# A change to a kernel

A Trainium2 kernel in Tile for eight cores. Each change is traced through the code before it is run; then its result is given, and at the end why.

## The inputs

From the reference program:

~~~python
D_MODEL = 2048
BATCH = 1
SEQ = 256
DEPTH = 2
CHUNK = 64
EPS = 1e-6
NEG_INF = -1e30
RET_HEADS = 8
RET_DK = D_MODEL // 16
RET_DV = D_MODEL // 16
RET_QK = RET_HEADS * RET_DK
RET_WIDTH = RET_HEADS * RET_DV
ROPE_BASE = 10000.0
POOL_WIDTH = D_MODEL - RET_WIDTH
POOL_WINDOWS = (2, 4, 8, 16)
POOL_GROUPS = len(POOL_WINDOWS)
POOL_GROUP_DIM = POOL_WIDTH // POOL_GROUPS
ATTN_HEADS = 32
KV_HEADS = 4
HEAD_DIM = D_MODEL // ATTN_HEADS
WINDOW = 128
WINDOW_CHUNKS = WINDOW // CHUNK
D_FF = 4 * D_MODEL
EVEN_IN = 2 * RET_QK + 2 * RET_WIDTH + POOL_WIDTH
ODD_IN = (ATTN_HEADS + 2 * KV_HEADS) * HEAD_DIM
N_EVEN = (DEPTH + 1) // 2
N_ODD = DEPTH // 2
kernel_name = "hybrid_retention_pool_swa_trunk"
_drawn_inputs = setup_float32
def setup_float32(seed: int = 0) -> dict:
    key = jax.random.key(0)
    ks = jax.random.split(key, 16)
    f32 = jnp.float32
    nrm = lambda k, shape, scale: (jax.random.normal(k, shape, f32) * scale)
    return {
        "x": nrm(ks[0], (BATCH, SEQ, D_MODEL), 1.0),
        "mix_norm": 1.0 + nrm(ks[1], (DEPTH, D_MODEL), 0.05),
        "mlp_norm": 1.0 + nrm(ks[2], (DEPTH, D_MODEL), 0.05),
        "w1": nrm(ks[3], (DEPTH, D_MODEL, D_FF), D_MODEL ** -0.5),
        "w2": nrm(ks[4], (DEPTH, D_FF, D_MODEL), D_FF ** -0.5),
        "rp_w_in": nrm(ks[5], (N_EVEN, D_MODEL, EVEN_IN), D_MODEL ** -0.5),
        "pool_w": nrm(ks[6], (N_EVEN, POOL_GROUPS, POOL_GROUP_DIM, POOL_GROUP_DIM), POOL_GROUP_DIM ** -0.5),
        "pool_scale": 1.0 + nrm(ks[7], (N_EVEN, POOL_WIDTH), 0.1),
        "rp_w_out": nrm(ks[8], (N_EVEN, D_MODEL, D_MODEL), D_MODEL ** -0.5),
        "attn_w_qkv": nrm(ks[9], (N_ODD, D_MODEL, ODD_IN), D_MODEL ** -0.5),
        "attn_b_qkv": nrm(ks[10], (N_ODD, ODD_IN), 0.02),
        "attn_sinks": nrm(ks[11], (N_ODD, ATTN_HEADS), 0.5),
        "attn_w_o": nrm(ks[12], (N_ODD, D_MODEL, D_MODEL), D_MODEL ** -0.5),
        "attn_b_o": nrm(ks[13], (N_ODD, D_MODEL), 0.02),
        "final_norm": 1.0 + nrm(ks[14], (D_MODEL,), 0.05),
    }
def setup_float32(seed=0):
    import zlib
    import numpy as np
    out = dict(_drawn_inputs(seed))
    spreads = {}
    factors = {'attn_b_qkv': 5.333, 'attn_sinks': 8.0, 'attn_b_o': 4.639}
    for name, (base, spread) in spreads.items():
        noise = np.random.default_rng([zlib.crc32(name.encode()), seed]).standard_normal(out[name].shape)
        drawn = base * np.exp(spread * noise) if base else spread * noise
        out[name] = __import__('jax').numpy.asarray(drawn.astype(out[name].dtype))
    for name, factor in factors.items():
        out[name] = (out[name] * factor).astype(out[name].dtype)
    return out
def setup_inputs():
    return {k: jnp.asarray(v).astype(jnp.bfloat16) for k, v in setup_float32(0).items()}
~~~

## The kernel

This version passes the check below.

~~~python
import numpy as np
import ml_dtypes
from concourse import bass, mybir
from concourse.replica_groups import PhysicalAddress, get_dma_mask_from_physical, logical_to_physical_core_id
BF, F32 = mybir.dt.bfloat16, mybir.dt.float32
ALU, ACTF = mybir.AluOpType, mybir.ActivationFunctionType
AX = mybir.AxisListType
PE = mybir.EngineType.PE
G8 = [list(range(8))]
EPS = 1e-6
A8 = ("core_a", "core_b", "hbm")
H8 = ("hbm", "core_a", "core_b")
def input_shard_spec():
    return {
        "x": (None, None, "hbm"),
        "mix_norm": (None, "hbm"),
        "rp_w_in": (None, "hbm", None),
        "w1": (None, None, A8),
        "w2": (None, A8, None),
        "rp_w_out": (None, None, H8),
        "attn_w_o": (None, None, H8),
        "pool_w": (None, ("core_a", "core_b"), None, "hbm"),
        "pool_scale": (None, A8),
        "mlp_norm": (None, H8),
        "final_norm": (H8,),
        "attn_b_o": (None, H8),
        "attn_sinks": (None, A8),
    }
def _tables():
    per = np.zeros((8, 128, 5, 128), np.float64)
    j = np.arange(128)
    for r in range(8):
        g = 1.0 - 2.0 ** (-5.0 - r)
        same = (j[:, None] // 64) <= (j[None, :] // 64)
        per[r, :, 0] = np.where(same, g ** np.abs(j[:, None] - j[None, :]), 0.0) * 128 ** -0.5
        per[r, :, 1] = g ** (128.0 + j[None, :] - j[:, None]) * 128 ** -0.5
        w = (2, 4, 8, 16)[r // 2]
        s, t = np.arange(256)[:, None], np.arange(256)[None, :]
        pm = np.where((s <= t) & (s > t - w), 1.0 / np.minimum(t + 1, w), 0.0) - (s == t)
        per[r, :, 2] = pm[:128, :128]
        per[r, :, 3] = pm[:128, 128:]
        per[r, :, 4] = pm[128:, 128:]
    half = 64
    inv = 10000.0 ** (-np.arange(half) / half)
    ang = np.arange(256)[None, :] * inv[:, None]
    cos = np.concatenate([np.cos(ang), np.cos(ang)], 0)
    sin = np.concatenate([-np.sin(ang), np.sin(ang)], 0)
    com = np.concatenate([np.eye(128), cos, sin], 1)
    return per.astype(ml_dtypes.bfloat16), com.astype(ml_dtypes.bfloat16)
def kernel(tc, ins, outs):
    nc = tc.nc
    out = outs[0]
    per_np, com_np = _tables()
    per_d, com_d = nc.inline_tensor(per_np, "percore_tab"), nc.inline_tensor(com_np, "common_tab")
    pid = nc.sync.partition_id()
    kv, ka, kp = [e.partition_id() % 2 for e in (nc.vector, nc.scalar, nc.tensor)]
    V, S, T, P = nc.vector, nc.scalar, nc.tensor, nc.gpsimd
    with (
        tc.sbuf_pool(name="wt", bufs=1) as wt,
        tc.sbuf_pool(name="sb", bufs=1) as sb,
        tc.psum_pool(name="ps", bufs=1) as ps,
    ):
        def acc():
            return ps.tile([128, 512], F32, name="acc", bufs=5)
        def sm():
            return ps.tile([128, 512], F32, name="sm", bufs=3)
        chain, pend, ev = [], [], [None]
        def sync_dep(a, b, why):
            tc.add_manual_dep(
                a.ins, b.ins.name,
                mybir.DependencyInfo(mybir.DependencyClass.Sync, mybir.DependencyReason.DATA),
                reason=why,
            )
        def load(dst, src, paced=True):
            pend.append((dst, src, paced))
        def flush(n, after=None, small=False):
            first = True
            while pend and (n > 0 or small and not pend[0][2]):
                dst, src, paced = pend.pop(0)
                d = nc.sync.dma_start(out=dst, in_=src)
                if paced:
                    if len(chain) >= 3:
                        sync_dep(d, chain[-3], "pace the weight stream")
                    if after is not None and first:
                        sync_dep(d, after, "let the exchange go first")
                    first = False
                    chain.append(d)
                    n -= 1
        early = wt.tile([128, 4096], BF, name="shared8k_b")
        xin = early[:, 0:2048].rearrange("p (h c) -> p h c", h=2)
        scr = early[:, 2048:4096].bitcast(F32)
        SX = wt.tile([128, 4096], BF, name="Wq")
        com = sb.tile([128, 128 + 512], BF, name="com")
        per = sb.tile([128, 5, 128], BF, name="per")
        vec1 = sb.tile([8, 128], BF, name="vec1")
        vec2 = sb.tile([16, 128], BF, name="vec2")
        bkv_bc = sb.tile([128, 2, 64], BF, name="bkv_bc")
        sk_bc = sb.tile([128, 4], BF, name="sk_bc")
        fg_bc = sb.tile([128, 256], BF, name="fg_bc")
        bo_bc = sb.tile([128, 256], BF, name="bo_bc")
        Win = wt.tile([128, 5, 8, 256], BF, name="shared24k")
        wi = ins["rp_w_in"][0].rearrange("(k p) n -> p k n", p=128)
        load(com[:, 0:128], com_d[:, 0:128], False)
        load(vec1[:], ins["mix_norm"][0].rearrange("(k p) -> k p", p=128), False)
        for h in range(2):
            load(xin[:, h], ins["x"][0, 128 * h:128 * h + 128, :], False)
        half = pid // 2
        for c in (0, 1, 2, 4, 3):
            load(Win[:, c], wi[:, :, bass.ds(1024 * c + half * 256, 256)])
            if c == 4:
                load(com[:, 128:640], com_d[:, 128:640], False)
        load(per[:], per_d[bass.ds(pid, 1)].rearrange("o p a b -> (o p) a b"), False)
        Wpl = wt.tile([128, 2, 128], BF, name="Wpl")
        load(Wpl[:], ins["pool_w"][0, 0].rearrange("(c p) n -> p c n", p=128), False)
        xs = sb.tile([128, 2, 256], BF, name="xs")
        load(xs[:], ins["x"][0, :, bass.ds(half * 256, 256)].rearrange("(h p) c -> p h c", p=128), False)
        load(vec2[0:1], ins["pool_scale"][:, :], False)
        two = lambda ap: ap.rearrange("(m p) -> m p", p=128)
        load(vec2[1:5], ins["mlp_norm"].rearrange("l (m p) -> (l m) p", p=128), False)
        load(vec2[5:7], two(ins["mix_norm"][1, bass.ds(half * 256, 256)]), False)
        load(vec2[7:9], two(ins["attn_b_qkv"][0, bass.ds(pid * 256, 256)]), False)
        Wo0 = wt.tile([128, 16, 256], BF, name="shared8k")
        for c in range(2):
            load(Wo0[:, 8 * c:8 * c + 8], ins["rp_w_out"][0].rearrange("(k p) n -> p k n", p=128)[:, 8 * c:8 * c + 8])
        def load_w1(l, name):
            W = wt.tile([128, 16, 1024], BF, name=name)
            src = ins["w1"][l].rearrange("(k p) n -> p k n", p=128)
            for c in range(4):
                for b in range(2):
                    load(W[:, 8 * b:8 * b + 8, 256 * c:256 * c + 256], src[:, 8 * b:8 * b + 8, 256 * c:256 * c + 256])
            return W
        W1a = load_w1(0, "W1a")
        W2a = wt.tile([128, 8, 2048], BF, name="W2a")
        w2src = [ins["w2"][l].rearrange("(k p) n -> p k n", p=128) for l in range(2)]
        for c in range(8):
            load(W2a[:, c], w2src[0][:, c])
        Wq = wt.tile([128, 16, 256], BF, name="Wq")
        Wkv = wt.tile([128, 2, 16, 64], BF, name="Wkv")
        wq = ins["attn_w_qkv"][0].rearrange("(k p) n -> p k n", p=128)
        load(Wkv[:, 0], wq[:, :, bass.ds(2048 + (pid // 2) * 64, 64)])
        load(Wkv[:, 1], wq[:, :, bass.ds(2304 + (pid // 2) * 64, 64)])
        load(bkv_bc[:, 0], ins["attn_b_qkv"][:, bass.ds(2048 + (pid // 2) * 64, 64)].partition_broadcast(128).rearrange("q o n -> q (o n)"), False)
        load(bkv_bc[:, 1], ins["attn_b_qkv"][:, bass.ds(2304 + (pid // 2) * 64, 64)].partition_broadcast(128).rearrange("q o n -> q (o n)"), False)
        for c in range(2):
            load(Wq[:, 8 * c:8 * c + 8], wq[:, 8 * c:8 * c + 8, bass.ds(pid * 256, 256)])
        load(sk_bc[:], ins["attn_sinks"][:, :].partition_broadcast(128).rearrange("q o n -> q (o n)"), False)
        load(fg_bc[:], ins["final_norm"][:].partition_broadcast(128), False)
        load(bo_bc[:], ins["attn_b_o"][:, :].partition_broadcast(128).rearrange("q o n -> q (o n)"), False)
        Wo1 = wt.tile([128, 16, 256], BF, name="shared8k")
        for c in range(2):
            load(Wo1[:, 8 * c:8 * c + 8], ins["attn_w_o"][0].rearrange("(k p) n -> p k n", p=128)[:, 8 * c:8 * c + 8])
        W1b = load_w1(1, "W1b")
        W2b0 = wt.tile([128, 6, 2048], BF, name="shared24k")
        W2b1 = wt.tile([128, 2, 2048], BF, name="shared8k_b")
        for c in range(8):
            load(W2b0[:, c] if c < 6 else W2b1[:, c - 6], w2src[1][:, c])
        W2 = [lambda k: W2a[:, k], lambda k: W2b0[:, k] if k < 6 else W2b1[:, k - 6]]
        W1 = [W1a, W1b]
        ident = com[:, 0:128]
        cosT, sinT = com[:, 128:384], com[:, 384:640]
        ident_f = sb.tile([128, 128], F32, name="ident_f")
        ones_f = sb.tile([128, 128], F32, name="ones_f")
        ones_b = sb.tile([128, 64], BF, name="ones_b")
        neg = sb.tile([128, 64], BF, name="neg")
        sq_tab = sb.tile([128, 1], F32, name="sq_tab")
        mhalf = sb.tile([128, 1], F32, name="mhalf")
        gain0 = sb.tile([128, 16], F32, name="gain0")
        col = sb.tile([128, 16], F32, name="col")
        skf = sb.tile([128, 4], F32, name="skf")
        kw = [sb.tile([128, 192], BF, name=f"kw{h}") for h in range(2)]
        vs = [sb.tile([128, 64], BF, name=f"vs{h}") for h in range(2)]
        vn = [sb.tile([128, 64], BF, name=f"vn{h}") for h in range(2)]
        EXf = [sb.tile([128, 8, 130], F32, name=f"EX{h}") for h in range(2)]
        EX = [t[:].bitcast(BF) for t in EXf]
        LB = [sb.tile([128, 2048], BF, name=f"LB{h}") for h in range(2)]
        CAT = [t[:].rearrange("p (r a t) -> p r a t", r=8, a=2) for t in LB]
        YR = [[t[:].rearrange("p (s r t) -> p s r t", s=2, r=8)[:, s] for s in range(2)] for t in LB]
        RX = sb.tile([128, 1540], BF, name="RX")
        xres = [sb.tile([128, 256], F32, name=f"xres{h}") for h in range(2)]
        n_sems = 33
        nsem = [0]
        with tc.collective(
            replica_groups=G8,
            shared_outs=[t[:] for t in EXf] + [t[:] for t in LB] + [RX[:]],
            sems=n_sems,
        ) as cc:
            def bcast(dst, src, **kw):
                s = cc.sems[nsem[0]]
                nsem[0] += 1
                inc = cc.remote_dma_broadcast_einops(dst, src, remote_sem=s, **kw)
                cc.wait_inc(s, inc, acquire=[dst])
            def pair_send(pieces):
                slots = []
                for _ in pieces:
                    slots.append(cc.sems[nsem[0]])
                    nsem[0] += 1
                for arm in tc.SwitchCoreId([mybir.EngineType.Pool], n=128):
                    phys = logical_to_physical_core_id(arm.logical ^ 1, arm.node_id_4)
                    to = PhysicalAddress.from_phys(phys, node_id=arm.node_id_4)
                    mask = get_dma_mask_from_physical(arm.pa.phys, phys)
                    for (lo, hi), sl in zip(pieces, slots):
                        cc.remote_dma(RX[:, lo:hi], SX[:, lo:hi], remote_sem=sl, pid=to.pnc, routing_id=to.rid, dma_engine_mask=mask)
                for (lo, hi), sl in zip(pieces, slots):
                    cc.wait_inc(sl, 16, acquire=[RX[:, lo:hi]])
            def adv(g, n=None):
                k = 0
                while n is None or k < n:
                    try:
                        next(g)
                    except StopIteration:
                        return False
                    k += 1
                return True
            def xk(h, k):
                b = k // 2
                return EX[h][:, 2 * (b % 4) + b // 4, 2 + (k % 2) * 128:130 + (k % 2) * 128]
            def x0(h, k):
                return EX[h][:, k // 2, (k % 2) * 128:(k % 2) * 128 + 128]
            def power(dst, src):
                P.tensor_tensor(dst, src, mhalf[:], ALU.pow)
            def stats(ss):
                st = sb.tile([128, 4], F32, name="st", bufs=4)
                V.tensor_scalar(st[:, 3:4], ss, 1.0 / 2048, EPS, ALU.mult, ALU.add)
                V.reciprocal(st[:, 0:1], st[:, 3:4])
                return st
            def stats_rstd(st):
                power(st[:, 1:2], st[:, 3:4])
            def stats_ag(h):
                ss = sb.tile([128, 1], F32, name="ss", bufs=2)
                V.tensor_reduce(ss[:], EXf[h][:, :, 0:130:129], axis=AX.XY, op=ALU.add)
                return stats(ss[:])
            pxs = [None, None]
            def send_prep(h, s):
                if s == 0:
                    pxs[h] = sb.tile([128, 130], F32, name="px", bufs=2)
                sq = sb.tile([128, 128], BF, name="sq", bufs=2)
                S.activation(sq[:], xres[h][:, 128 * s:128 * s + 128], ACTF.Square, accum_out=pxs[h][:, 129 * s:129 * s + 1])
            def send_T(h, s, g0, act=True):
                p = sm()
                T.transpose(p[:, 0:128], xres[h][:, 128 * s:128 * s + 128], ident_f[:])
                dst = pxs[h][:].bitcast(BF)[:, 2 + 128 * s:130 + 128 * s]
                g = col[:, g0 + s:g0 + s + 1]
                if s == 0 and act:
                    S.activation(dst, p[:, 0:128], ACTF.Copy, scale=g)
                else:
                    ev[0] = V.tensor_scalar(dst, p[:, 0:128], g, None, ALU.mult)
            def send_go(h, s=None):
                f = slice(0, 130) if s is None else slice(65 * s, 65 * s + 65)
                bcast(EXf[h][:, :, f], pxs[h][:, f], repeat="R p f -> S p R f")
            def send_piece(h, s, g0):
                send_T(h, s, g0, False)
                send_go(h, s)
            def warm(n, w=512, p=None):
                p = sm() if p is None else p
                for _ in range(n):
                    T.matmul(p[:, 0:w], ident, com[:, 128:640] if w == 512 else ident, start=True, stop=True)
            QK, VV, PG = 0, 512, 772
            def head():
                V.memset(ones_f[:], 1.0)
                V.memset(ones_b[:], 1.0)
                V.memset(neg[:], -1e30)
                P.memset(mhalf[:], -0.5)
                P.memset(vs[0][0:64], 0.0)
                p = sm()
                T.transpose(p[:, 0:4].bitcast(BF), vec1[:], ident[0:8, 0:8])
                V.tensor_copy(gain0[:, 0:8], p[:, 0:4].bitcast(BF))
                V.tensor_copy(ident_f[:], ident)
            st0 = [None, None]
            def xT(h):
                p = acc()
                pb = p[:].bitcast(BF)
                for i in range(8):
                    T.transpose(pb[:, 128 * i:128 * i + 128], xin[:, h, 128 * i:128 * i + 128], ident)
                n = 2 + h
                V.tensor_tensor(
                    EX[h][:, 0:n, 0:256].rearrange("p a (b t) -> p a b t", b=2),
                    pb[:, 0:256 * n].rearrange("p (a b t) -> p a b t", a=n, b=2),
                    gain0[:, 0:2 * n].rearrange("p (a b) -> p a b", a=n).unsqueeze(3).broadcast_to([128, n, 2, 128]),
                    ALU.mult,
                )
                for i in range(2 * n, 8):
                    S.activation(x0(h, i), pb[:, 128 * i:128 * i + 128], ACTF.Copy, scale=gain0[:, i:i + 1])
            def ss_col(t, h):
                return t[:, VV + 256 + 2 * h:VV + 258 + 2 * h].bitcast(F32)
            def xsq(h):
                junk = sb.tile([128, 8, 128], BF, name="ys", bufs=2)
                S.activation(junk[:].rearrange("p a t -> p (a t)"), xin[:, h], ACTF.Square, accum_out=ss_col(SX, h))
            def xstats():
                for h in range(2):
                    ss = sb.tile([128, 1], F32, name="ss", bufs=2)
                    V.tensor_tensor(ss[:], ss_col(SX, h), ss_col(RX, h), ALU.add)
                    st0[h] = stats(ss[:])
                    stats_rstd(st0[h])
            def xstats_half(h):
                V.tensor_scalar(st0[h][:, 2:3], st0[h][:, 1:2], 0.5, None, ALU.mult)
            def cols():
                p = sm()
                pb = p[:, 0:16].bitcast(BF)
                T.transpose(pb[:, 0:9], vec2[0:9], ident[0:9, 0:9])
                V.tensor_copy(col[:, 0:9], pb[:, 0:9])
            qkp, vp, pgp = [None, None], [None], [None, None]
            kr, vv, pp, rts = [None, None], [None, None], [None, None], [None, None]
            def head_ds(k, own):
                return bass.ds(k * 128 if own else 128 - k * 128, 128)
            def part(p, c, n, k, own):
                return p[:, c:c + 256 * n].rearrange("p (n m) -> p n m", n=n)[:, :, head_ds(k, own)]
            def m0_qk(h, s):
                if s == 0:
                    qkp[h] = acc()
                for m in range(2):
                    for k in range(8):
                        c = 256 * s + 128 * m
                        T.matmul(qkp[h][:, c:c + 128], Win[:, s, k, 128 * m:128 * m + 128], x0(h, k),
                                 start=(s + m + k == 0), stop=(k == 7), skip_group_check=True)
                if s == 1:
                    S.copy(SX[:, QK + 256 * h:QK + 256 * h + 256].rearrange("p (s t) -> p s t", s=2), part(qkp[h], 0, 2, ka, False))
            def m0_v(h):
                if h == 0:
                    vp[0] = acc()
                p = vp[0]
                for k in range(8):
                    T.matmul(p[:, 256 * h:256 * h + 256], x0(h, k), Win[:, 2, k],
                             start=(h + k == 0), stop=(k == 7), skip_group_check=True)
                if h == 1:
                    ev[0] = S.copy(SX[:, VV:VV + 256].rearrange("p (h t) -> p h t", h=2), part(p, 0, 2, ka, False))
            def m0_p(h):
                p = pgp[h] = acc()
                for k in range(8):
                    T.matmul(p[:, 0:256], x0(h, k), Win[:, 4, k], start=(k == 0), stop=(k == 7), skip_group_check=True)
            def m0_g(h):
                p = pgp[h]
                for k in range(8):
                    T.matmul(p[:, 256:512], x0(h, k), Win[:, 3, k], start=False, stop=(k == 7), skip_group_check=True)
                c = PG + 384 * h
                S.copy(SX[:, c:c + 256], p[:, 0:256])
                ev[0] = S.copy(SX[:, c + 256:c + 384], part(p, 256, 1, ka, False)[:, 0])
            def plus(dst, c, n=128):
                T.matmul(dst, ident, RX[:, c:c + n], start=False, stop=True, skip_group_check=True)
            def qk_sum(h):
                for s in range(2):
                    plus(part(qkp[h], 256 * s, 1, kp, True)[:, 0], QK + 256 * h + 128 * s)
            def m0_rope(h):
                z = part(qkp[h], 0, 2, kv, True)
                a = sb.tile([128, 2, 128], F32, name="f3", bufs=1)
                b = scr[:, 256 * h:256 * h + 256].rearrange("p (s t) -> p s t", s=2)
                tk = slice(128 * h, 128 * h + 128)
                c = cosT[:, tk].unsqueeze(1).broadcast_to([128, 2, 128])
                V.tensor_tensor(a[:], z, c, ALU.mult)
                for lo, hi in ((0, 64), (64, 0)):
                    V.tensor_tensor(
                        b[lo:lo + 64], z[hi:hi + 64],
                        sinT[lo:lo + 64, tk].unsqueeze(1).broadcast_to([64, 2, 128]), ALU.mult)
                r = sb.tile([128, 2, 128], BF, name="qkr", bufs=2)
                V.tensor_tensor(r[:], a[:], b, ALU.add)
                kr[h] = r
            def m0_vsum():
                for h in range(2):
                    plus(part(vp[0], 256 * h, 1, kp, True)[:, 0], VV + 128 * h)
                v = sb.tile([128, 2, 128], BF, name="v0", bufs=1)
                S.copy(v[:], part(vp[0], 0, 2, ka, True))
                vv[0], vv[1] = v[:, 0], v[:, 1]
            def m0_pg(h):
                c = PG + 384 * h
                p = pgp[h]
                plus(part(p, 256, 1, kp, True)[:, 0], c + 256)
                plus(p[:, 0:256], c, 256)
                g = part(p, 256, 1, ka, True)[:, 0]
                pt = sb.tile([128, 256], BF, name="pt", bufs=2)
                S.activation(pt[:], p[:, 0:256], ACTF.Copy, scale=st0[h][:, 1:2])
                pp[h] = pt
                th = sb.tile([128, 128], F32, name="th", bufs=2)
                S.activation(th[:], g, ACTF.Tanh, scale=st0[h][:, 2:3])
                ths[h] = th
            def m0_gate(h):
                gt = sb.tile([128, 128], F32, name="gt", bufs=2)
                V.scalar_tensor_tensor(gt[:], ths[h][:], 1.0, part(pgp[h], 256, 1, kv, True)[:, 0], ALU.add, ALU.mult)
                rt = sb.tile([128, 128], BF, name="rt", bufs=2)
                V.tensor_tensor(rt[:], ons[h][:], gt[:], ALU.mult)
                rts[h] = rt
            avo, mvs, ths = [None, None], [None, None], [None, None]
            cps, ons, dTs = [None, None], [None, None], [None, None]
            def m0_score(h):
                srcs = [(0, 0)] if h == 0 else [(0, 1), (1, 0)]
                p = sm()
                for n, (j, blk) in enumerate(srcs):
                    T.matmul(p[:, 128 * n:128 * n + 128], kr[j][:, 1], kr[h][:, 0], start=True, stop=True)
                sT = []
                for n, (j, blk) in enumerate(srcs):
                    s = sb.tile([128, 128], BF, name="sT", bufs=3)
                    V.scalar_tensor_tensor(s[:], p[:, 128 * n:128 * n + 128], st0[j][:, 0:1], per[:, blk], ALU.mult, ALU.mult)
                    sT.append((s, j))
                return sT
            def m0_av(h, sT):
                st = st0[h]
                o = sm()
                avo[h] = o
                for n, (s, j) in enumerate(sT):
                    T.matmul(o[:, 0:128], s[:], vv[j], start=(n == 0), stop=(n == len(sT) - 1))
                bs = sb.tile([128, 8], F32, name="bs", bufs=2)
                mv = sb.tile([128, 4], F32, name="mv", bufs=2)
                V.bn_stats(bs[:, 0:6], o[:, 0:128])
                V.bn_aggr(mv[:, 0:2], bs[:, 0:6])
                V.tensor_scalar(mv[:, 2:3], mv[:, 1:2], st[:, 0:1], EPS, ALU.mult, ALU.add)
                power(mv[:, 3:4], mv[:, 2:3])
                mvs[h] = mv
            def m0_norm(h):
                st, mv, o = st0[h], mvs[h], avo[h]
                V.tensor_scalar(mv[:, 2:3], mv[:, 3:4], st[:, 0:1], 0.5, ALU.mult, ALU.mult)
                on = sb.tile([128, 128], F32, name="on", bufs=2)
                V.scalar_tensor_tensor(mv[:, 3:4], mv[:, 0:1], -1.0, mv[:, 2:3], ALU.mult, ALU.mult)
                S.activation(on[:], o[:, 0:128], ACTF.Identity, scale=mv[:, 2:3], bias=mv[:, 3:4])
                ons[h] = on
            def m0_diff(h):
                d = sm()
                psrc = [(0, 0)] if h == 0 else [(0, 1), (1, 2)]
                for c in range(2):
                    for n, (j, blk) in enumerate(psrc):
                        T.matmul(d[:, 128 * c:128 * c + 128], pp[j][:, 128 * c:128 * c + 128], per[:, 2 + blk],
                                 start=(n == 0), stop=(n == len(psrc) - 1))
                dT = sb.tile([128, 2, 128], BF, name="dT", bufs=2)
                S.copy(dT[:], d[:, 0:256].rearrange("p (c t) -> p c t", c=2))
                dTs[h] = dT
            def m0_y(h):
                y = sm()
                for c in range(2):
                    T.matmul(y[:, 0:128], Wpl[:, c], dTs[h][:, c], start=(c == 0), stop=(c == 1))
                S.activation(cps[h][:, 1], y[:, 0:128], ACTF.Copy, scale=col[:, 0:1])
            def m0_fin(h):
                cps[h] = sb.tile([128, 2, 128], BF, name="cp", bufs=2)
                t = sm()
                tb = t[:, 0:64].bitcast(BF)
                T.transpose(tb, rts[h][:], ident)
                ev[0] = V.tensor_copy(cps[h][:, 0], tb)
            def m0_go(h):
                bcast(CAT[h], cps[h][:], repeat="R p a t -> S p R a t")
            def out_proj(h, W, kidx, first):
                p = acc()
                for R in range(8):
                    for s in range(2):
                        T.matmul(p[:, 0:256], CAT[h][:, R, s], W[:, kidx(R, s)],
                                 start=(R == 0 and s == 0), stop=(R == 7 and s == 1))
                    if R % 2:
                        yield
                for s in range(2):
                    c = slice(128 * s, 128 * s + 128)
                    V.tensor_tensor(xres[h][:, c], p[:, c], xs[:, h, c] if first else xres[h][:, c], ALU.add)
                    send_prep(h, s)
            def out_send(h, W, kidx, first, g0):
                for c in range(2):
                    p = acc()
                    cs = slice(128 * c, 128 * c + 128)
                    for R in range(8):
                        for s in range(2):
                            T.matmul(p[:, 0:128], CAT[h][:, R, s], W[:, kidx(R, s), cs],
                                     start=(R == 0 and s == 0), stop=(R == 7 and s == 1))
                        if c == 1 and R == 3:
                            send_piece(h, 0, g0)
                    V.tensor_tensor(xres[h][:, cs], p[:, 0:128], xs[:, h, cs] if first else xres[h][:, cs], ALU.add)
                    send_prep(h, c)
            uT = [None, None]
            mst = [None, None]
            def mlp_up(h, l, early=False):
                u = sb.tile([128, 8, 128], BF, name="uT", bufs=2)
                uT[h] = u
                for g in range(4):
                    p = acc()
                    if early and g == 0:
                        for s in range(2):
                            for f in range(2):
                                for k in range(s, 16, 2):
                                    T.matmul(p[:, 128 * f:128 * f + 128], W1[l][:, k, 128 * f:128 * f + 128], xk(h, k),
                                             start=(s + f + k == 0), stop=(k == 15), skip_group_check=True)
                                if s + f < 2:
                                    yield
                    for f in range(0 if early and g == 0 else 2):
                        ff = 2 * g + f
                        for k in range(16):
                            T.matmul(p[:, 128 * f:128 * f + 128], W1[l][:, k, 128 * ff:128 * ff + 128], xk(h, k),
                                     start=(k == 0), stop=(k == 15))
                            if k == 7:
                                yield
                        if f == 0:
                            yield
                    r = sb.tile([128, 256], BF, name="relu", bufs=2)
                    S.activation(r[:], p[:, 0:256], ACTF.Relu)
                    rv = r[:].rearrange("p (a t) -> p a t", a=2)
                    V.tensor_tensor(u[:, 2 * g:2 * g + 2], rv, rv, ALU.mult)
                    if g == 0:
                        mst[h] = stats_ag(h)
                    yield
            def w2v(l, k, s, g):
                return W2[l](k).rearrange("p (h j s c) -> p s j h c", h=2, j=4, s=2)[:, s, 2 * g:2 * g + 2]
            def evac(ys, g, p, act=False, by=None):
                src, dst = p[:].rearrange("p (a t) -> p a t", a=4), ys[:, 4 * g:4 * g + 4]
                if g == 0 or act:
                    ev[0] = S.copy(dst, src) if by is None else S.activation(dst, src, ACTF.Copy, scale=by)
                else:
                    ev[0] = V.tensor_copy(dst, src) if by is None else V.tensor_scalar(dst, src, by, None, ALU.mult)
            def pair_mm(h, l, s, pt):
                for k in range(8):
                    for g in range(2):
                        T.matmul(pt[g][:], uT[h][:, k], w2v(l, k, s, g), start=(k == 0), stop=(k == 7))
                    if k < 7:
                        yield
            def down(h, l, act=False):
                by = mst[h][:, 0:1] if l else None
                for s in range(2):
                    ys = sb.tile([128, 8, 128], BF, name="ys", bufs=2)
                    if not act:
                        pt = [acc(), acc()]
                        yield from pair_mm(h, l, s, pt)
                        for g in range(2):
                            evac(ys, g, pt[g], by=by)
                    else:
                        for g in range(2):
                            p = acc()
                            for k in range(8):
                                T.matmul(p[:], uT[h][:, k], w2v(l, k, s, g), start=(k == 0), stop=(k == 7))
                                if k in (1, 3, 5):
                                    yield
                            evac(ys, g, p, True, by)
                            if g == 0:
                                yield
                    bcast(YR[h][s], ys[:], rearrange="R p S t -> S p R t")
                    yield
            def down_k(h, l):
                pt = [[acc() for g in range(2)] for s in range(2)]
                for k in range(8):
                    for s in range(2):
                        for g in range(2):
                            T.matmul(pt[s][g][:], uT[h][:, k], w2v(l, k, s, g), start=(k == 0), stop=(k == 7))
                    if k < 7:
                        yield
                for s in range(2):
                    ys = sb.tile([128, 8, 128], BF, name="ys", bufs=2)
                    for g in range(2):
                        evac(ys, g, pt[s][g])
                    bcast(YR[h][s], ys[:], rearrange="R p S t -> S p R t")
                yield
            def mlp_acc(h, c, yr, pe):
                n = c.stop - c.start
                if pe:
                    y = sm()[:, 0:n]
                    for R in range(8):
                        T.matmul(y, ident, yr[:, R], start=(R == 0), stop=(R == 7))
                else:
                    y = sb.tile([128, n], F32, name="ysum", bufs=2)[:]
                    V.tensor_reduce(y, yr.rearrange("p r t -> p t r"), axis=AX.X, op=ALU.add)
                V.scalar_tensor_tensor(xres[h][:, c], y, mst[h][:, 0:1], xres[h][:, c], ALU.mult, ALU.add)
            def mlp_sum(h, s, pe=False):
                mlp_acc(h, slice(128 * s, 128 * s + 128), YR[h][s], pe)
                send_prep(h, s)
            qs = [None, None]
            def mix1_in(h):
                st = stats_ag(h)
                stats_rstd(st)
                dg = sb.tile([128, 128], F32, name="dg", bufs=2)
                V.tensor_scalar(dg[:], ident, st[:, 1:2], None, ALU.mult)
                pv, pm = acc(), [acc(), acc()]
                q = sb.tile([128, 2, 128], BF, name="q1", bufs=2)
                qs[h] = q
                for s in range(2):
                    for k in range(s, 16, 2):
                        T.matmul(pv[:, 0:128].rearrange("p (a t) -> p a t", a=2), xk(h, k), Wkv[:, :, k], start=(k == 0), stop=(k == 15))
                    for m in range(2):
                        for k in range(s, 16, 2):
                            T.matmul(pm[m][:, 0:128], Wq[:, k, 128 * m:128 * m + 128], xk(h, k), start=(k == 0), stop=(k == 15))
                        if s == 1 and m == 0:
                            rp = sm()
                            T.matmul(rp[:, 0:128], ones_f[:], dg[:], start=True, stop=True)
                    if s == 0:
                        yield
                rb = sb.tile([128, 128], F32, name="rb", bufs=2)
                S.copy(rb[:], rp[:, 0:128])
                kk = sb.tile([128, 2, 64], BF, name="kk", bufs=2)
                V.scalar_tensor_tensor(kk[:], pv[:, 0:64].unsqueeze(1).broadcast_to([128, 2, 64]), st[:, 1:2],
                                       bkv_bc[:, 0].unsqueeze(1).broadcast_to([128, 2, 64]), ALU.mult, ALU.add)
                kT = sm()[:, 0:64].bitcast(BF)
                T.transpose(kT, kk[:].rearrange("p a t -> p (a t)"), ident)
                S.copy(kw[h][:, 64:192], kT)
                if h == 0:
                    P.tensor_copy(kw[1][:, 0:64], kw[0][:, 128:192])
                for m in range(2):
                    z = sb.tile([128, 128], F32, name="z1", bufs=2)
                    V.tensor_tensor(z[:], pm[m][:, 0:128], rb[:], ALU.mult)
                    V.tensor_scalar(q[:, m], z[:], col[:, 7 + m:8 + m], None, ALU.add)
                V.scalar_tensor_tensor(vn[h][:], pv[:, 64:128], st[:, 1:2], bkv_bc[:, 1], ALU.mult, ALU.add)
                S.copy(vs[h][64:128], vn[h][0:64])
                if h == 0:
                    S.copy(vs[1][0:64], vn[0][64:128])
                yield
                V.tensor_tensor(xres[h][:], xres[h][:], bo_bc[:], ALU.add)
            def mix1_core(h):
                q = qs[h]
                sp = [sm(), sm()]
                for par in range(2):
                    for t in range(2):
                        for c in range(2):
                            pb = 64 * par
                            if h == 0 and c == 0:
                                T.matmul(sp[par][0:64, 128 * t:128 * t + 64], ones_b[pb:pb + 64], neg[pb:pb + 64], start=True, stop=True)
                                T.matmul(sp[par][0:64, 128 * t + 64:128 * t + 128], q[pb:pb + 64, t, 0:64],
                                         kw[h][pb:pb + 64, 64:128], start=True, stop=True)
                                continue
                            T.matmul(sp[par][64 * c:64 * c + 64, 128 * t:128 * t + 128], q[pb:pb + 64, t, 64 * c:64 * c + 64],
                                     kw[h][pb:pb + 64, 64 * c:64 * c + 128], start=True, stop=True)
                sv = [sp[par][:, 0:256].rearrange("p (t k) -> p t k", t=2) for par in range(2)]
                mx = sb.tile([128, 2, 2], F32, name="mx", bufs=1)
                nsk = skf[:].rearrange("p (a t) -> p a t", a=2)
                nm = sb.tile([128, 2, 2], F32, name="nm", bufs=1)
                sd = sb.tile([128, 2, 2], F32, name="sd", bufs=1)
                e = sb.tile([128, 2, 2, 128], BF, name="e1", bufs=1)
                den = sb.tile([128, 2, 2], F32, name="den", bufs=1)
                es = sb.tile([128, 2, 2], F32, name="es", bufs=1)
                for par in range(2):
                    V.tensor_reduce(mx[:, par], sv[par], axis=AX.X, op=ALU.max)
                    V.scalar_tensor_tensor(nm[:, par], mx[:, par], -0.125, nsk[:, par], ALU.mult, ALU.min)
                    V.tensor_tensor(sd[:, par], nm[:, par], nsk[:, par], ALU.subtract)
                for par in range(2):
                    for t in range(2):
                        S.activation(e[:, par, t], sv[par][:, t], ACTF.Exp, scale=0.125, bias=nm[:, par, t:t + 1],
                                     accum_out=den[:, par, t:t + 1])
                    S.activation(es[:, par], sd[:, par], ACTF.Exp)
                for par in range(2):
                    V.tensor_tensor(den[:, par], den[:, par], es[:, par], ALU.add)
                    V.reciprocal(den[:, par], den[:, par])
                    for t in range(2):
                        V.tensor_scalar(e[:, par, t], e[:, par, t], den[:, par, t:t + 1], None, ALU.mult)
                yield
                pt = sm()
                ptb = pt[:, 0:256].bitcast(BF).rearrange("p (a t i) -> p a t i", a=2, t=2)
                for par in range(2):
                    for t in range(2):
                        T.transpose(ptb[:, par, t], e[:, par, t], ident)
                    if par == 0:
                        yield
                pT = sb.tile([128, 2, 2, 128], BF, name="pT", bufs=1)
                V.tensor_copy(pT[:, 0], ptb[:, 0])
                S.copy(pT[:, 1], ptb[:, 1])
                yield
                o = sm()
                ov = o[:, 0:256].rearrange("p (t i) -> p t i", t=2)
                for par in range(2):
                    for c in range(2):
                        vw = vs[h] if c == 0 else vn[h]
                        T.matmul(ov[64 * par:64 * par + 64, :, 64 * c:64 * c + 64], vw[:], pT[:, par, :, 64 * c:64 * c + 64],
                                 start=True, stop=True)
                cp = sb.tile([128, 2, 128], BF, name="cp", bufs=2)
                ev[0] = V.tensor_copy(cp[:], ov)
                bcast(CAT[h], cp[:], repeat="R p a t -> S p R a t")
            EXv = [t[:].rearrange("p r f -> p (r f)") for t in EXf]
            fe = lambda buf, w: buf[:, 0:8 * w].rearrange("p (r f) -> p r f", r=8)
            YE = LB[1][:, 1024:1536].rearrange("p (r t) -> p r t", r=8)
            YF = [LB[1][:, 1536 + 256 * e:1792 + 256 * e].rearrange("p (r t) -> p r t", r=8) for e in range(2)]
            FA, FB, FC = fe(EXv[0], 130), fe(EXv[1], 98), fe(RX[:].bitcast(F32), 34)
            cut = [
                [(slice(0, 128), YR[0][0], FA[:, :, 0:65], True), (slice(128, 256), YR[0][1], FA[:, :, 65:130], False)],
                [(slice(0, 128), YR[1][0], FB[:, :, 0:65], True), (slice(128, 192), YE, FB[:, :, 65:98], False),
                 (slice(192, 224), YF[0], FC[:, :, 0:17], True), (slice(224, 256), YF[1], FC[:, :, 17:34], False)],
            ]
            wide = [[(slice(0, 256), FA)], [(slice(0, 192), FB), (slice(192, 256), FC)]]
            def down_last(h, l):
                by = mst[h][:, 0:1]
                for i, (c, yr, _, _) in enumerate(cut[h]):
                    n = c.stop - c.start
                    ys = sb.tile([128, 8, n], BF, name={128: "ys", 64: "e1", 32: "dT"}[n], bufs=1 if n == 64 else 2)
                    if n == 128:
                        pt = [acc(), acc()]
                        yield from pair_mm(h, l, 0, pt)
                        for g in range(2):
                            evac(ys, g, pt[g], by=by)
                    else:
                        p = acc()[:, 0:8 * n]
                        for k in range(8):
                            w = W2[l](k).rearrange("p (h j w) -> p j h w", h=2, j=4)[:, :, :, c]
                            T.matmul(p, uT[h][:, k], w, start=(k == 0), stop=(k == 7))
                            if k in (1, 3, 5):
                                yield
                        S.activation(ys[:], p.rearrange("p (a t) -> p a t", a=8), ACTF.Copy, scale=by)
                    bcast(yr, ys[:], rearrange="R p S t -> S p R t")
                    yield
            def fin_sum(h, i, pe=False):
                c, yr, dst, pre = cut[h][i]
                n = c.stop - c.start
                px = sb.tile([128, n // 2 + 1], F32, name=f"pxf{n}", bufs=2)
                data, ss = (px[:, 1:n // 2 + 1], px[:, 0:1]) if pre else (px[:, 0:n // 2], px[:, n // 2:n // 2 + 1])
                if pe:
                    x = sm()[:, 0:n]
                    T.matmul(x, ident_f[:], xres[h][:, c], start=True, stop=False)
                    for R in range(8):
                        T.matmul(x, ident, yr[:, R], start=False, stop=(R == 7))
                else:
                    y = sb.tile([128, n], F32, name="ysum", bufs=1)
                    V.tensor_reduce(y[:], yr.rearrange("p r t -> p t r"), axis=AX.X, op=ALU.add)
                    x = xres[h][:, c]
                    V.tensor_tensor(x, y[:], x, ALU.add)
                sq = sb.tile([128, n], BF, name="sq", bufs=2)
                S.activation(sq[:], x, ACTF.Square, accum_out=ss)
                V.tensor_tensor(data.bitcast(BF), x, fg_bc[:, c], ALU.mult)
                bcast(dst, px[:], repeat="R p f -> S p R f")
            fin_st = [None, None]
            def fin_ss(h, i):
                _, _, dst, pre = cut[h][i]
                if i == 0:
                    fin_st[h] = sb.tile([128, 8], F32, name="fst", bufs=2)
                st = fin_st[h]
                V.tensor_reduce(st[:, 7:8], dst[:, :, 0 if pre else dst.shape[2] - 1], axis=AX.X, op=ALU.add)
                if i == len(cut[h]) - 1:
                    S.activation(st[:, 6:7], st[:, 7:8], ACTF.Sqrt, scale=1.0 / 2048, bias=st[:, i - 1:i])
                    V.reciprocal(st[:, 5:6], st[:, 6:7])
                else:
                    V.tensor_scalar(st[:, i:i + 1], st[:, 7:8], 1.0 / 2048, EPS if i == 0 else st[:, i - 1:i], ALU.mult, ALU.add)
            def fin_out(h):
                fin_ss(h, len(cut[h]) - 1)
                r = fin_st[h][:, 5:6]
                fo = wt.tile([128, 2048], BF, name="Wq")
                f8 = fo[:].rearrange("p (h j w) -> p j h w", h=2, j=4)
                for kk in range(2):
                    for i, (c, buf) in enumerate(wide[h]):
                        n = c.stop - c.start
                        src = buf[:, :, 1:1 + n // 2].bitcast(BF).rearrange("p (j h) c -> p j h c", h=2)[:, :, kk]
                        if i:
                            S.activation(f8[:, :, kk, c], src, ACTF.Copy, scale=r)
                        else:
                            V.tensor_scalar(f8[:, :, kk, c], src, r, None, ALU.mult)
                    nc.sync.dma_start(out=out[0, 128 * h:128 * h + 128, 1024 * kk:1024 * kk + 1024], in_=fo[:, 1024 * kk:1024 * kk + 1024])
            with tc.manual_schedule(engines={PE, mybir.EngineType.SP, mybir.EngineType.DVE, mybir.EngineType.Activation, mybir.EngineType.Pool}):
                flush(5, small=True)
                head()
                warm(14, 128)
                xT(0)
                xT(1)
                warm(4, 128)
                m0_qk(0, 0)
                m0_qk(1, 0)
                m0_qk(0, 1)
                pair_send([(QK, QK + 256)])
                xsq(0)
                xsq(1)
                m0_qk(1, 1)
                m0_v(0)
                m0_v(1)
                pair_send([(QK + 256, PG)])
                flush(2, ev[0])
                m0_p(0)
                qk_sum(0)
                m0_rope(0)
                m0_g(0)
                pair_send([(PG, PG + 384)])
                flush(1, ev[0])
                m0_p(1)
                xstats()
                sT0 = m0_score(0)
                qk_sum(1)
                m0_vsum()
                m0_rope(1)
                m0_g(1)
                pair_send([(PG + 384, PG + 768)])
                m0_av(0, sT0)
                warm(3, 512, qkp[0])
                sT1 = m0_score(1)
                flush(2, ev[0])
                xstats_half(0)
                xstats_half(1)
                cols()
                m0_pg(0)
                warm(2, 512, qkp[0])
                m0_norm(0)
                m0_gate(0)
                m0_av(1, sT1)
                m0_diff(0)
                warm(3, 512, qkp[0])
                m0_fin(0)
                m0_y(0)
                m0_go(0)
                flush(1, ev[0])
                m0_pg(1)
                m0_norm(1)
                m0_gate(1)
                warm(2, 512, qkp[0])
                m0_diff(1)
                warm(4, 512, qkp[0])
                m0_fin(1)
                m0_y(1)
                m0_go(1)
                flush(1, ev[0])
                warm(3, 512, qkp[1])
                k0 = lambda R, s: 8 * s + R
                out_send(0, Wo0, k0, True, 1)
                warm(2, 512, qkp[1])
                send_piece(0, 1, 1)
                flush(11, ev[0])
                adv(out_proj(1, Wo0, k0, True))
                for s in range(2):
                    send_T(1, s, 1, False)
                send_go(1)
                warm(2)
                a, b = mlp_up(0, 0, True), mlp_up(1, 0)
                adv(a)
                adv(b, 4)
                da = down_k(0, 0)
                adv(da, 6)
                adv(b, 2)
                adv(da)
                flush(2)
                flush(2, ev[0])
                adv(b, 6)
                mlp_sum(0, 0, True)
                mlp_sum(0, 1, True)
                send_piece(0, 0, 5)
                adv(b, 1)
                send_piece(0, 1, 5)
                flush(6, ev[0])
                adv(b)
                db = down(1, 0, True)
                adv(db, 1)
                i0 = mix1_in(0)
                adv(i0)
                adv(db, 2)
                V.tensor_scalar(skf[:].rearrange("p (a t) -> p a t", a=2), sk_bc[:].rearrange("p (t a) -> p a t", a=2), -1.0, None, ALU.mult)
                c0 = mix1_core(0)
                adv(c0, 1)
                adv(db, 4)
                adv(c0, 1)
                adv(db, 1)
                adv(c0, 1)
                adv(db, 1)
                adv(c0)
                flush(2, ev[0])
                adv(db)
                k1 = lambda R, s: 2 * R + s
                out_send(0, Wo1, k1, False, 3)
                mlp_sum(1, 0, True)
                send_piece(0, 1, 3)
                flush(1, ev[0])
                mlp_sum(1, 1, True)
                for s in range(2):
                    send_T(1, s, 5)
                send_go(1)
                flush(8, ev[0])
                warm(2)
                a = mlp_up(0, 1, True)
                adv(a, 8)
                i1 = mix1_in(1)
                adv(i1)
                adv(a, 1)
                c1 = mix1_core(1)
                adv(c1, 1)
                adv(a, 5)
                adv(c1, 1)
                adv(a, 1)
                adv(c1, 1)
                adv(c1)
                flush(100, ev[0])
                S.activation(sq_tab[:], ones_f[:, 0:1], ACTF.Sqrt)
                adv(a)
                da = down(0, 1)
                adv(da, 7)
                adv(out_proj(1, Wo1, k1, False))
                adv(da, 1)
                for s in range(2):
                    send_T(1, s, 3, False)
                send_go(1)
                adv(da)
                b = mlp_up(1, 1)
                adv(b, 4)
                fin_sum(0, 0)
                adv(b, 4)
                fin_sum(0, 1)
                adv(b)
                db = down_last(1, 1)
                fin_ss(0, 0)
                adv(db, 2)
                fin_out(0)
                adv(db)
                fin_sum(1, 0)
                fin_sum(1, 1, True)
                fin_sum(1, 2, True)
                fin_sum(1, 3, True)
                for i in range(3):
                    fin_ss(1, i)
                fin_out(1)
~~~

## The check

Each version is built for the chip and then run in the instruction-level simulator with its race detector on. The run must end, and the outputs must be finite and agree with the reference within bounds. A version can fail by a data race, a semaphore race, a deadlock, NaN or inf, wrong values, a read of memory that it has not written, or a refusal by the build. The simulator fills memory that was never written with NaN and refuses most reads of bytes that still belong to an earlier tile. Tile gives a tile its slot at its first write; tiles of one tag take their slots in the order in which the code first writes them, while other ready work may be reordered; a deadlock over slots is found when the kernel is built.

## Change 1, to the kernel above

~~~diff
--- before.py
+++ after.py
@@ -741,7 +741,7 @@
                 m0_v(0)
                 m0_v(1)
                 pair_send([(QK + 256, PG)])
-                flush(2, ev[0])
+                flush(1, ev[0])
                 m0_p(0)
                 qk_sum(0)
                 m0_rope(0)
~~~

### Trace

1. There is one hunk. `flush(2, ev[0])` becomes `flush(1, ev[0])`, after the second `pair_send` and before `m0_p(0)`. It issues one paced load fewer from `pend`. It touches no semaphore, tag or shape directly, but every later `flush` starts one paced entry earlier in the list.

2. Order of paced entries in `pend`: Win ×5, Wo0 ×2, W1a ×8, W2a ×8 (`for c in range(8): load(W2a[:, c], ...)`), Wkv ×2, Wq ×2, Wo1 ×2, W1b ×8, W2b ×8. Unpaced entries lie between them. `flush` stops when `n` reaches 0, unless `small` is set and the head entry is unpaced. `flush(5, small=True)` therefore issues the five Win loads and then per, Wpl, xs and the vec2 rows, stopping at Wo0 chunk 0. This is unchanged.

3. Calls from the hunk to `out_send(0, Wo0, ...)`:
   - passing code: 2, 1, 2, 1, 1 = 7 paced loads, which are Wo0 0–1 and W1a 0–4;
   - changed code: 1, 1, 2, 1, 1 = 6 paced loads, which are Wo0 0–1 and W1a 0–3.

   Is Wo0 complete before its first read? Its chunk 1 is now issued by `flush(1, ev[0])` after the third `pair_send`, still ahead of `out_send(0, Wo0, k0, True, 1)`. That closes it.

4. `flush(11, ev[0])`:
   - passing code: W1a 5–7 (3) and W2a 0–7 (8), exactly 11;
   - changed code: W1a 4–7 (4) and W2a 0–6 (7), also 11. W2a chunk 7 stays at the head of `pend`.

   W1a is complete before `mlp_up(0, 0, True)`, so the up projections read written bytes.

5. Is W2a chunk 7 written before it is read? After `adv(a)` and `adv(b, 4)` come `da = down_k(0, 0)`, `adv(da, 6)`, `adv(b, 2)`, `adv(da)`, and only then `flush(2)`. In `down_k`, each trip issues four matmuls with `w2v(l, k, s, g)` and yields `if k < 7`. `adv(da, 6)` runs k = 0..5. `adv(da)` runs k = 6 and k = 7. At k = 7, `W2[0](7)` is `W2a[:, 7]`. No `flush` lies between `flush(11, ev[0])` and this point, so no DMA into `W2a[:, 7]` has been emitted.

6. Could other bytes stand there legitimately, or could the later load be moved ahead? `W2a` is the only tile of its tag in `wt`, with `bufs=1`, and its only writers are the `load(W2a[:, c], ...)` entries. Columns 0–6 give the tile its slot, while column 7 is untouched. Its load is emitted by the first `flush(2)` after `adv(da)`. A write that the code places after a read becomes a write-after-read dependency, so it waits for the matmuls rather than feeding them. Moreover PE and SP are both in `manual_schedule(engines=...)`. The read of 2048 bf16 values per partition is of never-written memory on every schedule.

7. What follows from the read: the simulator's fill is NaN, so all four accumulators `pt[s][g]` would become NaN at their `stop=(k == 7)` matmul. `evac` would copy that into `ys`, and `bcast(YR[h][s], ...)` would spread it. The NaN is a consequence; the unwritten read comes first.

8. Remaining shifted flushes:
   - `flush(2)`: W2a 7, Wkv 0.
   - `flush(2, ev[0])`: Wkv 1, both bkv loads, Wq 0.
   - `flush(6, ev[0])`: Wq 1, sk, fg, bo, Wo1 0–1, W1b 0–2. This precedes `mix1_in(0)` and the `sk_bc` read, so those close.
   - `flush(2)`, `flush(1)`, `flush(8)`: W1b 3–4, 5, then W1b 6–7 and W2b 0–5. W1b is complete before `mlp_up(0, 1, True)`.
   - `flush(100, ev[0])` drains the rest before `down(0, 1)`.

   Only W2a chunk 7 crosses its reader.

9. Could the shift instead deadlock first? `sync_dep(d, chain[-3], ...)` always points to an earlier DMA, and `ev[0]` to an already emitted copy. The late W2a 7 load waits only on earlier matmuls, while those matmuls wait on no write of it. No cycle is formed.

10. Forecast: the certain fault is the k = 7 trip of `down_k(0, 0)`, reading `W2a[:, 7]` before any write to it. It is met first as a read of never-written memory, with NaN as its aftermath. No race or hang precedes it.

Verdict before the run: it reads memory that it has not written, or goes out of bounds (chance of passing: 2 in 100).

### Result

The version read memory that it had not written, or went out of bounds.

~~~text
concourse.bass_interp.WorkerFailure: Worker process crashed during simulation: 1 (exit code 1), 2 (exit code 1), 3 (exit code 1), 4 (exit code 1), 5 (exit code 1), 6 (exit code 1), 7 (exit code 1), 8 (exit code 1)
Worker 1 raised RuntimeError: Attempt to read data for sbuf tensor W2a_126 (id: 21) accessed memory that's uninitialized
(The other workers' errors are in this exception's `raised`, and on stderr.)
~~~

## Trying a fix

Step 5 found this fault: `W2a_126` (id 21) in Worker 1's message is `W2a`, whose column 7 `down_k(0, 0)` reads unwritten. The repair must issue 23 paced loads through `flush(11, ev[0])`; the changed code issues 5 + 6 + 11 = 22, so that call takes 12.

~~~diff
--- before.py
+++ after.py
@@ -790,5 +790,5 @@
                 warm(2, 512, qkp[1])
                 send_piece(0, 1, 1)
-                flush(11, ev[0])
+                flush(12, ev[0])
                 adv(out_proj(1, Wo0, k0, True))
                 for s in range(2):
~~~

`flush(12, ev[0])` issues W1a 4–7 and W2a 0–7, so column 7 is written before `da` is built, and every later `flush` starts where it did in the passing kernel. The first change still defers Wo0 chunk 1 and W1a 1, 2 and 4, each issued before its reader. No tile, slot or semaphore count changes, and each pacing edge points backwards. The small risk is a timing-dependent fault among the moved loads. Chance of passing: 96 in 100.

The patched version passed the check.

The run confirms that one more load in that call cures the unwritten read; it does not isolate the slice, and the patched version was not run on a chip. The shortened `flush(1, ev[0])` after the second `pair_send` stays; the missing load is made up in the later call, and no order is given up. "defers Wo0 chunk 1 and W1a 1, 2 and 4" is false: W1a 0, 2, 3 and 4 move to a later `flush` call, while W1a 1 stays in `flush(2, ev[0])`.

## Why change 1 failed

The deciding rule comes from code and message together: `load` only queues an entry, the DMA exists only once `flush` pops it, and in the simulator a matmul may not read unwritten SBUF. A DMA placed after the read is ordered behind it and cannot feed it.

In the passing kernel the exact total of 7 + 11 = 18 paced loads (Wo0 2, W1a 8, W2a 8) protected this read; the eleven alone did not.

A chip would multiply whatever bytes lay in that slice (not run).

The trace in hindsight. The forecast was right. Step 5 decided it, on the shifted count of step 4.

Step 9 is false in "waits only on earlier matmuls": that load also carries `sync_dep(d, chain[-3], ...)`, and chain[-3] is then the W2a chunk 4 load. It is false too in "already emitted copy": at `flush(11, ev[0])`, `ev[0]` is the `V.tensor_scalar` of `send_T`. Both targets are emitted earlier, so no cycle arises.

The recounts in steps 3, 4 and 8 hold. The slice remains derived from code, though the patched version, which emits that load before the read, passed. The NaN spread of step 7 was not observed, since the simulator stopped at the read.

To carry over. When a count in a shared load queue changes, recount the entries issued before each later reader, and check that the last chunk of every weight is emitted before the matmul that reads it.
